# A change to a kernel

A Trainium2 kernel in raw Bass. Each change is traced through the code before it is run; then its result is given, and at the end why.

## The inputs

From the reference program:

~~~python
D_MODEL = 1024
BATCH = 1
SEQ = 256
DEPTH = 2
D_MIX = D_MODEL
SSD_INNER = D_MODEL // 2
SSD_HEAD_DIM = 64
SSD_HEADS = SSD_INNER // SSD_HEAD_DIM
SSD_GROUPS = 2
SSD_HEADS_PER_GROUP = SSD_HEADS // SSD_GROUPS
SSD_STATE = 64
SSD_CONV = 4
SSD_CHUNK = 128
SSD_CONV_DIM = SSD_INNER + 2 * SSD_GROUPS * SSD_STATE
DT_MIN = 0.001
DT_MAX = 0.1
MLA_HEADS = 4
MLA_Q_RANK = D_MODEL // 4
MLA_KV_RANK = D_MODEL // 8
MLA_NOPE = 64
MLA_ROPE = 32
MLA_V = 64
MLA_OUT = MLA_HEADS * MLA_V
MLA_SCALE = (MLA_NOPE + MLA_ROPE) ** -0.5
MLA_Q_BLOCK = 128
ROPE_THETA = 10000.0
GM_GROUPS = 4
GM_GROUP_DIM = 64
GM_WIDTH = GM_GROUPS * GM_GROUP_DIM
GM_CHUNK = 128
IN_SIZES = (SSD_INNER, SSD_INNER, SSD_GROUPS * SSD_STATE, SSD_GROUPS * SSD_STATE, SSD_HEADS,
            MLA_Q_RANK, MLA_KV_RANK, MLA_ROPE, GM_WIDTH, GM_WIDTH)
D_IN = sum(IN_SIZES)
D_FF = 2816
N_EXPERTS = 8
TOP_K = 2
DN_ALPHA = (2 * DEPTH) ** 0.25
DN_BETA = (8 * DEPTH) ** -0.25
LN_EPS = 1e-5
RMS_EPS = 1e-6
def setup_inputs(seed=0):
    out = dict(first_inputs(seed))
    for name, value in second_inputs(seed + 1).items():
        if name != "x":
            out[name + "_2"] = value
    return out
def setup_inputs(seed=0):
    import zlib
    import numpy as np
    out = dict(_drawn_inputs(seed))
    spreads = {}
    factors = {'ssd_conv_b': 3.813,
     'ssd_d': 4.956,
     'ssd_norm_w': 4.964,
     'mla_q_norm': 8.0,
     'mla_kv_norm': 8.0,
     'gm_ln_g': 8.0,
     'gm_ln_b': 8.0,
     'b_mod_2': 3.017,
     'norm_mix_2': 8.0,
     'moba_q_norm_2': 8.0,
     'moba_k_norm_2': 8.0,
     'moba_out_norm_2': 8.0,
     'diff_q_norm_2': 8.0,
     'diff_k_norm_2': 8.0,
     'diff_lambda_2': 4.617,
     'diff_subln_2': 8.0,
     'norm_ffn_2': 7.094}
    for name, (base, spread) in spreads.items():
        noise = np.random.default_rng([zlib.crc32(name.encode()), seed]).standard_normal(out[name].shape)
        drawn = base * np.exp(spread * noise) if base else spread * noise
        out[name] = __import__('jax').numpy.asarray(drawn.astype(out[name].dtype))
    for name, factor in factors.items():
        out[name] = (out[name] * factor).astype(out[name].dtype)
    return out
~~~

## The kernel

This version passes the check below. Parts that the changes do not touch are left out, as marked.

~~~python
from contextlib import ExitStack, nullcontext
import concourse.bass as bass
from concourse import mybir
F32 = mybir.dt.float32
I32 = mybir.dt.int32
F32R = mybir.dt.float32r
ALU = mybir.AluOpType
ACT = mybir.ActivationFunctionType
AXX = mybir.AxisListType.X
ALPHA = (2 * 2) ** 0.25
LAM_INIT = [0.2, 0.35550906759096926]
MLA_SCALE = 96 ** -0.5
NEG = -1e30
NS = 6
NH = 3
NG = 3
SLOT = 2048
C_ID, C_TRI, C_MASK, C_SM, C_IOTA, C_ROPE, C_INV, C_ONE = 0, 128, 256, 640, 768, 896, 960, 968
C_ALL = 1096
# ... lines 20 to 27 left out
    def last(self):
        return self.sem, self.n
class Counting:
    def wait_ge(self, sem, value):
        return self
    def then_inc(self, sem, by):
        return self
# ... lines 35 to 49 left out
        self.i, self.held = 0, [None] * len(self.tiles)
# ... lines 51 to 53 left out
        before, self.held[b] = self.held[b], key
        self.of_key[key] = self.tiles[b]
        return self.tiles[b], before
    def of(self, *key):
        return self.of_key.get(key, self.tiles[0])
def hybrid_kernel(nc, a, out):
    ctx = ExitStack()
    with ctx:
# ... lines 62 to 72 left out
        ring, ring_lo = zip(*[sb_over(f"ring{i}", [128, SLOT], f"ring_lo{i}") for i in range(NS)])
        ring_hi = [sb(f"ring_hi{i}", [128, SLOT], F32R) for i in range(NH)]
        X = sb("X", [128, 2, 1024])
# ... lines 76 to 78 left out
        YT, yl = sb_over("YT", [128, 8, 256], "yl")
        PT = sb("PT", [128, 4304])
        YK = sb("YK", [128, 2, 1024])
# ... lines 82 to 88 left out
        cst = sb("cst", [128, C_ALL])
        pA = sb("pA", [128, 82])
        pB = sb("pB", [128, 36])
# ... lines 92 to 94 left out
        csil = sb("csil", [128, 16])
        small = sb("small", [128, 2, 24])
# ... lines 97 to 100 left out
        dlam = PT[:, 0:512].rearrange("p (l c) -> p l c", l=2)
# ... lines 102 to 112 left out
        pos = sb("pos", [128, 2], I32)
# ... lines 114 to 120 left out
        sstat = sb("sstat", [128, 96])
        lam = sb("lam", [128, 4])
        bank = [ctx.enter_context(nc.psum_tensor(f"bank{i}", [128, 512], F32)) for i in range(8)]
        Y = [bank[0:2], bank[2:4]]
        R = Banks(bank[4:8])
        R2 = Banks(bank[1:4])
# ... lines 127 to 133 left out
        inv2 = cst[:, C_INV:C_INV + 8]
        ones = cst[:, C_ONE:C_ONE + 128]
        zc = PT[:, 0:1024].rearrange("p (t c) -> p t c", t=2)
        P1 = PT[:, 1024:2896].rearrange("p (t c) -> p t c", t=2)
        QKf = QK[:, :, :, :].rearrange("p a b c -> p (a b c)")
        qTm = QKf[0:96, 0:1024].rearrange("p (h c) -> p h c", h=4)
        kTm = QKf[0:96, 1024:2048].rearrange("p (h c) -> p h c", h=4)
# ... lines 141 to 146 left out
        xc = YTf[:, 0:6 * 259].rearrange("p (k c) -> p k c", k=6)
        xv = XNf[:, 0:1536].rearrange("p (k c) -> p k c", k=6)
        rows1 = QKf[:, 0:2048].rearrange("p (t c) -> p t c", t=2)
        xtok = YK[:, :, 0:512]
        xdt = YTf[:, 0:1024].rearrange("p (t c) -> p t c", t=2)
# ... lines 152 to 154 left out
        lat = P1[:, :, 8:392]
# ... lines 156 to 177 left out
        def stat(n, *name):
            if name not in columns:
                if column[0] + n > 256:
                    column[0] = 0
                columns[name] = st[:, column[0]:column[0] + n]
                column[0] += n
            return columns[name]
        def bc(v, shape):
            return v.to_broadcast(shape)
        def acc_of(j):
            return acc[:, 1024 * j:1024 * j + 1024]
        ED = [[v.rearrange("p (h l) -> p h l", h=8) for v in pair] for pair in ((gate[1][:, :], gate[2][:, :]), (acc_of(0), acc_of(1)))]
        plan, where = [], {}
        def block(key, *parts):
            where[key] = len(plan)
            plan.append((key, parts))
# ... lines 194 to 201 left out
        def mods(*which):
            return [(("mod", m, j, p), (kview(2, 1024), krows(mod_src(m)[256 * p:256 * p + 256, 1024 * j:1024 * j + 1024])))
                    for m, j in which for p in range(4)]
# ... lines 205 to 207 left out
        def rowblocks(key, w):
            return [((*key, i), (kview(2, 1024), krows(w[256 * i:256 * i + 256, :]))) for i in ((2, 3, 0, 1) if key[0] == "wout" else range(4))]
# ... lines 210 to 233 left out
        def weave(main, extra, lead=2, tail=1):
            res, e = [], 0
            for i, b in enumerate(main):
                res.append(b)
                upto = min(len(extra), max(0, -(-(i + 1 - lead) * len(extra) // (len(main) - lead - tail))))
                res += extra[e:upto]
                e = upto
            return res
        def put_blocks(blocks):
            for b in blocks:
# ... lines 244 to 251 stand in the diff
        put_blocks(weave(moe_blocks(), mods((4, 2)), 6, 6))
        IN_MOE = [(4, 2)]
        for l in range(2):
            win2 = [(("win2", l, i), (kview(8, 256), krows(a["w_in_2"][l][:, 256 * i:256 * i + 256]))) for i in range(12)]
# ... lines 256 to 262 stand in the diff
        STAGE = [("win", 0, 1280), ("ffn", 0, "w1", 0), ("win", 1, 1280), ("moe", 0, "w13", 0, 0),
                 ("win2", 0, 0), ("ffn2", 0, "w1", 0), ("win2", 1, 0), ("ffn2", 1, "w1", 0)]
        END = [("wout", 0, 1), ("ffn", 0, "w2", 10), ("wout", 1, 1), ("moe", 0, "w13", 0, 0),
               ("wout2", 0, 3), ("ffn2", 0, "w2", 10), ("wout2", 1, 3), ("ffn2", 1, "w2", 10)]
# ... lines 267 to 274 stand in the diff
                if j == 2:
# ... lines 276 to 289 left out
        main, many, few = Signals("main"), Signals("many"), Signals("few")
        s_acc, s_pool, s_drain = signal("acc"), signal("pool"), [signal("drain_" + e) for e in ("pe", "act", "dve")]
# ... lines 292 to 296 left out
        signals = [*main.all(), *many.all(), *few.all(), s_acc, s_pool, *s_drain, *s_ring, s_c2, s_cst, s_x, s_pa, s_pb, s_pd,
                   s_sm, s_ang, *s_rows.values(), s_ws, s_mla, s_out, *s_bias]
        counting = [True]
        def at(*name):
            if counting[0]:
                return main.act.sem, 0
            return when[name]
        def home(s, i):
# ... lines 305 to 310 stand in the diff
            for k in range(i + 2, i + look + 1):
                if k >= len(split) or (split[k][0:2] != split[i][0:2] and split[k][0] in ("win", "ffn", "win2", "ffn2")):
                    return min(k - 1, len(split) - 1)
            return min(i + look, len(split) - 1, moe0 + EARLY - 1 if i < moe0 else len(split))
        def tensor_program(pe):
# ... lines 316 to 321 left out
            def psum2(*key):
                ps, before = R2.take(key)
                if before is not None:
                    pe.wait_ge(*at("free", *before))
                return ps
# ... lines 327 to 334 left out
            def gemv(key):
                _, m, j, p = key
                w, ps = ring[where[key] % NS][:, :].rearrange("p (k c) -> p k c", k=2), Y[0][j]
                R.of_key["sum", m, j] = ps
                pe.wait_ge(*at("c silu"))
                pe.wait_ge(*at("arrived", where[key]))
                for k in range(2):
                    col = 2 * p + k + (0 if m < 4 else 8)
# ... lines 343 to 348 stand in the diff
                for i in range(8):
                    x = pe.matmul(ps[:, i:i + 1], v[:, 128 * i:128 * i + 128], ones[:, 0:1], start=False, stop=i == 7)
# ... lines 351 to 356 stand in the diff
                        pe.wait_ge(*at("acc", m, j))
                        for i in range(8):
                            x = pe.matmul(ps[:, i:i + 1], v[:, 128 * i:128 * i + 128], ones[:, 0:1], start=True, stop=True)
                        x.then_inc(*main.small(("sum", m, j)))
# ... lines 361 to 377 left out
            def out_block(name, l, i, y_free, first):
                summed(turn_of[name, l, i])
                pe.wait_ge(*at("y", name, l, i))
                if first:
                    for z in y_free:
                        pe.wait_ge(*at(*z))
                for t in range(2):
                    x = out_products(name, l, i, t, first, False)
                x.then_inc(*main.prod(("use", "main", (name, l, i))))
# ... lines 387 to 491 left out
            def mixer1(l, m):
# ... lines 493 to 540 left out
                def heads_turned():
                    for src, nm, ready in ((Qtok, "qT", "roped q"), (Ktok, "kT", "k tokens")):
                        for hp in range(2):
                            ps = psum(*M, nm, hp)
                            if hp == 0:
                                pe.wait_ge(*at(*M, ready))
                                if nm == "kT":
                                    pe.wait_ge(*at(*M, "kv tokens"))
                            for i in range(4):
                                h, t = 2 * hp + i // 2, i % 2
                                x = pe.transpose(ps[0:96, 128 * i:128 * i + 128], src[:, t, h, :], ident)
                            x.then_inc(*main.turn((*M, nm, "turned", hp)))
# ... lines 553 to 606 left out
                def spatial_weights():
# ... lines 608 to 611 left out
                    x.then_inc(*main.turn((*M, "ws turned")))
                def spatial():
                    ps = psum(*M, "gm")
                    pe.wait_ge(*at(*M, "wsT"))
                    pe.wait_ge(*at(*M, "gv", 1))
                    for c in range(2):
# ... lines 618 to 630 stand in the diff
                token_block(1792, 256)
                mla = attention((*M, "mla"), mla_heads(l))
                next(mla)
# ... lines 634 to 648 left out
                across_chunks()
                next(mla)
# ... lines 651 to 659 stand in the diff
                M = ("m2", l)
# ... lines 661 to 742 left out
            def moe_all():
                y_free = [("r", 2, t, h) for t in range(2) for h in range(2)]
                for e in range(8):
                    swiglu(many, ("moe", e), 3, y_free)
                    y_free = [("many", e, "kept", t, h) for t in range(2) for h in range(2)]
# ... lines 748 to 823 left out
            pe.wait_ge(*at("cst"))
            pe.wait_ge(*at("c rows"))
# ... lines 826 to 835 stand in the diff
            first_sum(1)
            pe.wait_ge(*at("pA rows"))
            x = pe.transpose(Y[1][1][:, 0:82], prmA[0:82, :], ident[0:82, 0:82])
            x.then_inc(*main.turn(("pA turned",)))
            pe.wait_ge(*at("pB rows"))
            pe.wait_ge(*at("pD"))
            x = pe.transpose(Y[1][0][:, 0:36], prmB[0:36, :], ident[0:36, 0:36])
            x.then_inc(*main.turn(("pB turned",)))
# ... lines 844 to 905 left out
        def scalar_program(act):
            done = [0]
            def high_halves(s, upto):
                while done[0] <= upto:
# ... lines 910 to 919 left out
                    act.activation(ring_hi[i % NH][:, 0:z], ring[n % NS][:, 0:z], ACT.Copy).then_inc(*s.hi(("hi", home(s, i), i)))
                    done[0] += 1
            def sd(name, ss):
                act.wait_ge(*at(*name, "var"))
                act.activation(ss, ss, ACT.Sqrt).then_inc(*main.act((*name, "sd")))
            def summed(place):
                for m, j in sums.get(place, []):
                    if j == 2:
                        for h in range(2):
# ... lines 929 to 935 stand in the diff
                act.activation(warm[:, :], ones[:, 0:1], ACT.Sqrt)
# ... lines 937 to 964 left out
            def mixed(M, steps, scale):
                for kk in steps:
                    if kk < 2:
                        act.wait_ge(*at(*M, "yT", "turned", kk))
                        ps = R.of(*M, "yT", kk)
                        for i in range(2):
                            x = act.activation(YT[:, 2 * kk + i, :], ps[:, 256 * i:256 * i + 256], ACT.Copy, scale=scale(2 * kk + i))
                            x.then_inc(*main.act())
                        main.act.when[("free", *M, "yT", kk)] = main.act.last()
                        act.wait_ge(*main.act.last())
                    else:
                        act.wait_ge(*at(*M, "yT", 2 * kk + 1))
                    act.activation(hh[:, 2 * kk:2 * kk + 2, :], YT[:, 2 * kk:2 * kk + 2, :], ACT.Copy).then_inc(*main.act((*M, "yh", kk)))
# ... lines 978 to 1028 left out
            def mixer1(l, m):
                M = ("m1", l)
                pc = 41 * l
                def token_block(c0, n):
# ... lines 1033 to 1036 left out
                    if c0 < 512:
                        act.activation(zc[:, :, c0:c0 + n], pv, ACT.Copy).then_inc(*main.act((*M, "z", c0), ("free", *M, "token", c0)))
                    else:
                        act.activation(P1[:, :, c0 - 1280:c0 - 1280 + n], pv, ACT.Copy).then_inc(*main.act((*M, "p1", c0), ("free", *M, "token", c0)))
                def feature_block(c0):
                    high_halves(main, ahead(turn_of["win", l, c0]))
                    summed(turn_of["win", l, c0])
                    ch = (c0 - 512) // 128
                    act.wait_ge(*at(*M, "feature", c0))
# ... lines 1046 to 1055 stand in the diff
                    for j, (k0, nk) in enumerate(((0, 2), (2, 1))):
                        act.wait_ge(*at(*M, "lat turned", j))
                        if j == 0 and l == 0:
                            act.wait_ge(*at("pA"))
# ... lines 1060 to 1065 left out
                def latents_projected():
                    for t in range(2):
                        act.wait_ge(*at(*M, "q", t))
                        ps = R.of(*M, "q", t)
                        act.activation(Qtok[:, t, :, :], ps[:, 0:384].rearrange("p (h c) -> p h c", h=4), ACT.Copy).then_inc(
                            *main.act((*M, "q tokens", t), ("free", *M, "q", t)))
                        act.wait_ge(*at(*M, "kv", t))
# ... lines 1073 to 1078 stand in the diff
                    act.wait_ge(*main.act.last())
                    act.activation(dt_, u_, ACT.Ln, bias=ones[:, 0:1]).then_inc(*main.act((*M, "ln")))
                    act.activation(sstat[:, 80:88], small[:, l, 8:16], ACT.Exp).then_inc(*main.act((*M, "rate")))
                def gates():
                    act.wait_ge(*main.act.last())
                    act.activation(G2[:, :, :], P1[:, :, 424:936], ACT.Gelu).then_inc(*main.act((*M, "gelu")))
# ... lines 1085 to 1108 left out
                def scale(kc):
                    return pA[:, pc + 30 + kc:pc + 31 + kc]
                def out_block(i):
                    high_halves(main, ahead(turn_of["wout", l, i]))
                    summed(turn_of["wout", l, i])
# ... lines 1114 to 1119 left out
                feature_block(768)
                latents_projected()
# ... lines 1122 to 1127 stand in the diff
                differences(1)
                next(mla)
# ... lines 1130 to 1137 left out
                next(mla)
                token_block(256, 256)
                next(mla)
# ... lines 1141 to 1149 stand in the diff
                out_block(1)
            def mixer2(l, m):
                M = ("m2", l)
                def project(i, dst, *waits):
# ... lines 1154 to 1160 left out
                def squares(gi):
                    act.wait_ge(*main.act.last())
                    if gi >= 2:
                        act.wait_ge(*at(*M, "roped", gi - 2))
                    s3 = qsq[:, 1024 * (gi % 2):1024 * (gi % 2) + 1024].rearrange("p (t c) -> p t c", t=2)
                    act.activation(s3, GB[:, gi % 2, :, :], ACT.Square).then_inc(*main.act((*M, "squares", gi)))
# ... lines 1167 to 1215 left out
                def scale(kc):
# ... lines 1217 to 1376 left out
        def vector_program(dve):
# ... lines 1378 to 1380 left out
            def settled():
                dve.wait_ge(*vec.last())
            def gemv(key):
                _, m, j, p = key
                w, v = ring[where[key] % NS][:, :].rearrange("p (k c) -> p k c", k=2), acc_of(j)
                if key == begins[m, j]:
                    dve.wait_ge(*at("bias", m, j))
                    if m == 0 and j == 0:
                        dve.wait_ge(*at("c silu"))
                dve.wait_ge(*at("arrived", where[key]))
                for k in range(2):
                    col = 2 * p + k + (0 if m < 4 else 8)
                    if key != begins[m, j] or k:
                        dve.wait_ge(*s_acc.last())
                    x = dve.scalar_tensor_tensor(v, w[:, k, :], csil[:, col:col + 1], v, ALU.mult, ALU.add)
                    x.then_inc(*s_acc(("mod used", m, j, p), ("acc", m, j)))
# ... lines 1397 to 1490 left out
            def mixed(M, steps, name, l, evac):
                for kk in steps:
                    if kk >= 2:
                        dve.wait_ge(*at(*M, "yT", "turned", kk))
                        ps = R.of(*M, "yT", kk)
                        for i in range(2):
                            x = evac(YT[:, 2 * kk + i, :], ps[:, 256 * i:256 * i + 256])
                            x.then_inc(*vec((*M, "yT", 2 * kk + i), ("free", *M, "yT", kk)))
                    z = slice(2 * kk, 2 * kk + 2)
                    dve.wait_ge(*at(*M, "yh", kk))
                    dve.tensor_tensor(yl[:, z, :], YT[:, z, :], hh[:, z, :].bitcast(F32), ALU.subtract).then_inc(*vec(("y", name, l, kk)))
# ... lines 1502 to 1515 left out
            def boundary(m, y_of, ready):
                def rows(t, h):
# ... lines 1518 to 1583 left out
                            dve.tensor_scalar(r[1], r[1], heads[i]["lam"], None, ALU.mult).then_inc(*vec())
# ... lines 1585 to 1598 left out
            def mixer1(l, m):
                M = ("m1", l)
                pc = 41 * l
# ... lines 1602 to 1604 left out
                def block(name, i):
                    low_halves(main, ahead(turn_of[name, l, i]))
                    summed(turn_of[name, l, i])
# ... lines 1608 to 1630 stand in the diff
                    for t in range(2):
                        dve.tensor_scalar(lat[:, t, 0:256], P1[:, t, 8:264], ssq[:, t:t + 1], None, ALU.mult)
                        x = dve.tensor_scalar(lat[:, t, 256:384], P1[:, t, 264:392], sskv[:, t:t + 1], None, ALU.mult)
                    x.then_inc(*vec((*M, "lat")))
                def roped():
# ... lines 1636 to 1644 left out
                    for t in range(2):
                        x = dve.tensor_copy(Ktok[:, t, :, 64:96], bc(P1[:, t, 392:424].unsqueeze(1), [128, 4, 32]))
# ... lines 1647 to 1657 stand in the diff
                    dve.wait_ge(*at(*M, "p1", 1280))
                    dve.tensor_tensor(v1_, P1[:, :, 0:8], bc(small[:, l, 0:8].unsqueeze(1), [128, 2, 8]), ALU.add).then_inc(*vec())
# ... lines 1660 to 1752 left out
                def across_chunks():
                    dve.wait_ge(*at(*M, "ecs"))
                    for g in range(2):
# ... lines 1756 to 1758 left out
                        dve.tensor_tensor(h4(xdt[:, 0, 256 * g:256 * g + 256]), h4(R.of(*M, "yo", g)[:, 0:256]), bc(ecs()[:, 4 * g:4 * g + 4].unsqueeze(2), [128, 4, 64]), ALU.mult).then_inc(
                            *vec(("free", *M, "yo", g)))
                    settled()
                    dve.tensor_tensor(xtok[:, 1, :], xtok[:, 1, :], xdt[:, 0, :], ALU.add).then_inc(*vec())
# ... lines 1763 to 1780 stand in the diff
                block("win", 1536)
# ... lines 1782 to 1792 left out
                mla = attention((*M, "mla"), mla_heads(l), MLA_SCALE)
# ... lines 1794 to 1811 left out
                across_chunks()
# ... lines 1813 to 1823 stand in the diff
                M = ("m2", l)
                def block(name, i):
                    summed(turn_of[name, l, i])
                    low_halves(main, ahead(turn_of[name, l, i]))
                def sums_of_squares(gi):
                    sq = qsq[:, 1024 * (gi % 2):1024 * (gi % 2) + 1024].rearrange("p (t h d) -> p t h d", t=2, h=8)
                    ss = stat(16, *M, "qk", gi)
                    dve.wait_ge(*at(*M, "squares", gi))
                    dve.tensor_reduce(ss.rearrange("p (t h) -> p t h", t=2), sq, AXX, ALU.add).then_inc(*vec())
                def normed(gi):
                    ss = stat(16, *M, "qk", gi)
# ... lines 1835 to 1854 left out
                def group_norm(name, c0, nh, scratch):
# ... lines 1856 to 1859 left out
                    ss = stat(2 * nh, *M, name + " ss")
# ... lines 1861 to 1873 left out
                def evac(dst, src):
                    return dve.tensor_scalar(dst, src, pB[:, 18 * l + 17:18 * l + 18], 1.0 - LAM_INIT[l], ALU.mult, ALU.mult)
# ... lines 1876 to 1958 left out
                dve.tensor_tensor(posm, ps[:, 0:16].rearrange("p (t c) -> p t c", t=2), picked, ALU.mult).then_inc(*vec(("free", "places")))
# ... lines 1960 to 1988 left out
            def moe_picked():
# ... lines 1990 to 2056 left out
                for j in range(89):
# ... lines 2058 to 2060 left out
                        turn(j - 1)
                    if j:
# ... lines 2063 to 2109 stand in the diff
            for t in range(2):
                spread(0, t, X, lambda t, h: ("x",))
            for t in range(2):
                normalized(0, t, X)
# ... lines 2114 to 2120 stand in the diff
                gemv(mods_left.pop(0))
# ... lines 2122 to 2149 left out
            begun, summed_up = done[0], (list(mods_left), s_acc.n)
# ... lines 2151 to 2180 left out
        def gpsimd_program(pool):
            def row(dst, src, landed):
                pool.dma_start(dst, src.partition_broadcast(128)).then_inc(*landed)
            def bias(m, *js):
                for j in js:
# ... lines 2186 to 2190 left out
                    src = a["ada_b"][m // 2, m % 2] if m < 4 else a["b_mod_2"][(m - 4) // 2, 3072 * (m % 2):3072 * (m % 2) + 3072]
# ... lines 2192 to 2203 left out
            def edges(l):
# ... lines 2205 to 2210 stand in the diff
                ln_rows(2 * l + 1, YK, a["post_ln_g"][l, 0], a["post_ln_b"][l, 0])
                pool.wait_ge(*at("Y", "wout", l, 1))
                ln_rows(2 * l + 2, YTr if l else rows1, a["post_ln_g"][l, 1], a["post_ln_b"][l, 1])
            pool.dma_start(pos[:, :], a["positions_2"][0].rearrange("(t p) -> p t", p=128), allow_slow_non_contiguous=True).then_inc(*s_ang())
# ... lines 2215 to 2220 stand in the diff
                row(small[:, l, 0:8], a["ssd_dt_bias"][l], s_sm())
                row(small[:, l, 8:16], a["ssd_a_log"][l], s_sm())
# ... lines 2223 to 2225 left out
            pool.dma_start(rtr[:, :, :], krows(a["moe_router"][0])).then_inc(*s_sm(("small",), ("router rows",)))
# ... lines 2227 to 2248 left out
        def sync_program(sp):
            def load(s, n):
                key, parts = plan[n]
                if n >= NS:
                    old = plan[n - NS][0]
# ... lines 2254 to 2260 stand in the diff
            sp.dma_start(cst[:, :], a["cst"]).then_inc(*s_cst(("cst",)))
            sp.dma_start(X[:, :, :], a["x"][0].rearrange("(t p) n -> p t n", p=128)).then_inc(*s_x(("x",)))
            for n in range(NS):
                load(main, n)
            def rows(tile, landed, r0, src):
                sp.dma_start(tile[r0:r0 + src.shape[0], 0:src.shape[1]], src).then_inc(*landed)
# ... lines 2267 to 2306 left out
        def _(e):
            sync_program(nc.sync)
        @blk.gpsimd
        def _(e):
            gpsimd_program(nc.gpsimd)
        @blk.scalar
        def _(e):
            scalar_program(nc.scalar)
        @blk.vector
        def _(e):
            vector_program(nc.vector)
        @blk.tensor
        def _(e):
# ... lines 2320 to 2326 left out
def _constants():
# ... lines 2328 to 2338 left out
    for t in range(2):
        ang = ((np.arange(128, dtype=np.float32) + 128 * t)[:, None] * inv[None, :]).astype(np.float32)
# ... lines 2341 to 2360 left out
~~~

## The check

Each version is built for the chip and then run in the instruction-level simulator with its race detector on. The run must end, and the outputs must be finite and agree with the reference within bounds. A version can fail by a data race, a semaphore race, a deadlock, NaN or inf, wrong values, a read of memory that it has not written, or a refusal by the build. The simulator fills memory that was never written with NaN and refuses most reads of bytes that still belong to an earlier tile.

## Change 1, to the kernel above

~~~diff
--- before.py
+++ after.py
@@ -244,8 +244,13 @@
                 block(*b)
         first_mods, first_win = mods((0, 0), (0, 1)), win_blocks(0)
         put_blocks(first_mods[:6] + first_win[:1] + first_mods[6:])
-        put_blocks(weave(first_win[1:] + rowblocks(("wout", 0), a["w_out"][0]), mods((0, 2), (1, 0), (1, 1)), 1))
-        ON_PE = [("mod", 0, 0, 0), ("mod", 0, 1, 0)]
+        own, next_ = mods((0, 2)), mods((1, 0), (1, 1))
+        for i, n in enumerate((0, 1, 1, 1, 1, 2, 2)):
+            put_blocks(first_win[1 + i:2 + i] + own[i:i + 1] + next_[:n])
+            next_ = next_[n:]
+        put_blocks(first_win[8:] + rowblocks(("wout", 0), a["w_out"][0]))
+        ON_PE = [("mod", 0, 0, 0), ("mod", 0, 1, 0)] + [("mod", 0, 2, p) for p in range(4)]
+        WHOLE = [("wout", l, i) for l in range(2) for i in (2, 3)]
         put_blocks(weave(ffn_blocks(("ffn", 0), a["ffn_w1"][0], a["ffn_w3"][0], a["ffn_w2"][0]),
                          mods((1, 2), (2, 0), (2, 1), (2, 2), (3, 0), (3, 1), (4, 0), (4, 1))))
         put_blocks(weave(win_blocks(1) + rowblocks(("wout", 1), a["w_out"][1]), mods((3, 2))))
@@ -256,7 +261,7 @@
             put_blocks(weave(win2, mods((5, 0), (5, 1)) if l == 0 else []) + rowblocks(("wout2", l), a["w_out_2"][l]))
             put_blocks(weave(ffn_blocks(("ffn2", l), a["w_gate_2"][l], a["w_up_2"][l], a["w_down_2"][l]),
                              mods((5, 2), (6, 0), (6, 1), (6, 2), (7, 0), (7, 1), (7, 2)) if l == 0 else []))
-        split = [key for key, _ in plan if key[0] != "mod"]
+        split = [key for key, _ in plan if key[0] != "mod" and key not in WHOLE]
         turn_of = {key: i for i, key in enumerate(split)}
         moe0, moe1 = turn_of["moe", 0, "w13", 0, 0], turn_of["moe", 7, "w2", 10]
         EARLY = 2
@@ -267,8 +272,11 @@
         sums = {}
         for m in range(8):
             for j in range(3):
+                if (m, j) == (0, 2):
+                    sums[turn_of["win", 0, 1024]] = [(0, 2)]
+                    continue
                 n = where["mod", m, j, 3]
-                i = 2 + next((turn_of[k] for k, _ in plan[n:] if k[0] != "mod"), len(split))
+                i = 2 + next((turn_of[k] for k, _ in plan[n:] if k in turn_of), len(split))
                 while i < len(split) and split[i][2] == "w3":
                     i += 1
                 need, place = turn_of[STAGE[m]], (m, "start")
@@ -305,6 +313,8 @@
             return s.part if moe0 + EARLY <= i <= moe1 else "main"
         def used_in(s, i):
             return s.part if moe0 <= i <= moe1 else "main"
+        def use_of(s, key):
+            return "use", "main" if key in WHOLE else used_in(s, turn_of[key]), key
         def tile_of(i):
             return ring_hi[i % NH], ring_lo[where[split[i]] % NS]
         def ahead(i, look=2):
@@ -343,6 +353,23 @@
                     for i in range(8):
                         x = pe.matmul(ps[:, i:i + 1], w[:, k, 128 * i:128 * i + 128], csil[:, col:col + 1], start=p == 0 and k == 0 and i == 0, stop=False)
                 x.then_inc(*main.prod(("mod used", m, j, p)))
+            def first_gate(p):
+                key = "mod", 0, 2, p
+                w = ring[where[key] % NS][:, :].rearrange("p (k c) -> p k c", k=2)
+                for h in range(2):
+                    if p == 0:
+                        psum2("gatesum", 0, h)
+                pe.wait_ge(*at("arrived", where[key]))
+                for k in range(2):
+                    for h in range(2):
+                        x = pe.matmul(R2.of("gatesum", 0, h)[:, :], bc(csil[:, 2 * p + k:2 * p + k + 1], [128, 128]), w[:, k, 512 * h:512 * h + 512],
+                                      start=p == 0 and k == 0, stop=False)
+                x.then_inc(*main.prod(("mod used", 0, 2, p)))
+                if p == 3:
+                    pe.wait_ge(*at("bias", 0, 2))
+                    for h in range(2):
+                        x = pe.matmul(R2.of("gatesum", 0, h)[:, :], ones, acc_of(2)[:, 512 * h:512 * h + 512], start=False, stop=True)
+                        x.then_inc(*main.small(("gatesum", 0, h), ("sum", 0, 2)))
             def first_sum(j):
                 ps, v = Y[0][j], acc_of(j)
                 pe.wait_ge(*at("acc", 0, j))
@@ -351,6 +378,8 @@
                 x.then_inc(*main.small(("sum", 0, j)))
             def summed(place):
                 for m, j in sums.get(place, []):
+                    if (m, j) == (0, 2):
+                        continue
                     v = acc_of(j)
                     if j < 2:
                         ps = psum("sum", m, j)
@@ -618,13 +647,33 @@
                         for g in range(4):
                             x = pe.matmul(ps[:, 256 * c + 64 * g:256 * c + 64 * g + 64], wsT[:, g, :], G2[:, c, 256 + 64 * g:320 + 64 * g], start=True, stop=True)
                     x.then_inc(*main.small((*M, "gm")))
+                def whole_block(i, y_free, first):
+                    key = "wout", l, i
+                    w = ring[where[key] % NS]
+                    pe.wait_ge(*at("arrived", where[key]))
+                    pe.wait_ge(*at("y", *key))
+                    for z in y_free:
+                        pe.wait_ge(*at(*z))
+                    for t in range(2):
+                        for k in range(2):
+                            for h in range(2):
+                                c = 1024 * k + 512 * h
+                                x = pe.matmul(Y[t][h][:, :], YT[:, 2 * i + k, 128 * t:128 * t + 128], w[:, c:c + 512], start=first and k == 0, stop=False)
+                    x.then_inc(*main.prod(("use", "main", key)))
+                def gate_block(p):
+                    if l == 0:
+                        first_gate(p)
                 token_block(1280, 256)
                 token_block(1536, 256)
+                gate_block(0)
                 feature_block(512)
+                gate_block(1)
                 latents_turned()
                 feature_block(768)
+                gate_block(2)
                 latents_projected()
                 feature_block(1024)
+                gate_block(3)
                 decays()
                 differences(0)
                 heads_turned()
@@ -651,9 +700,9 @@
                 spatial()
                 late = [[(*M, "mla"), (*M, "gated")]] * 2
                 to_features((*M, "yT"), YK, late, range(2, 4))
-                out_block("wout", l, 2, [(*M, "mla")] + [("free", *key) for key in R2.held if key], True)
+                whole_block(2, [(*M, "mla")] + [("free", *key) for key in R2.held if key], True)
                 R2.start()
-                out_block("wout", l, 3, [], False)
+                whole_block(3, [], False)
                 to_features((*M, "yT"), YK, [[(*M, "ssd")]] * 2, range(2))
                 last_blocks("wout", l, 0, 1)
             def mixer2(l, m):
@@ -826,10 +875,10 @@
             ps = psum("c")
             x = pe.transpose(ps[:, 0:16], prmC[0:16, :], ident[0:16, 0:16])
             x.then_inc(*main.turn(("c turned",)))
+            gemv(ON_PE[0])
             pe.wait_ge(*at("pD rows"))
             x = pe.transpose(Y[1][0][:, 0:80], prmD[0:80, :], ident[0:80, 0:80])
             x.then_inc(*main.turn(("pD turned",)))
-            gemv(ON_PE[0])
             to_features(("h", 0), XN, [[("xn", 0, 0)], [("xn", 0, 1)]])
             gemv(ON_PE[1])
             first_sum(0)
@@ -929,7 +978,7 @@
                             act.wait_ge(*at("gatesum", m, h))
                             if h == 0 and m >= NG:
                                 act.wait_ge(*at("r", m - NG, 1, 1))
-                            ps = R.of("gatesum", m, h)
+                            ps = R2.of("gatesum", 0, h) if m == 0 else R.of("gatesum", m, h)
                             act.activation(gate[m % NG][:, 512 * h:512 * h + 512], ps[:, :], ACT.Identity, bias=(ones[:, 0:1] if m < 4 else 0.0)).then_inc(
                                 *main.act(("gate", m, h), ("free", "gatesum", m, h)))
             def roots_next():
@@ -1046,10 +1095,24 @@
                     ps = R.of(*M, "feature", c0)
                     act.activation(xc[:, ch:ch + 2, 3:259], ps[:, :].rearrange("p (k c) -> p k c", k=2), ACT.Copy).then_inc(
                         *main.act((*M, "xc", ch), ("free", *M, "feature", c0)))
+                    if c0 == 512:
+                        act.wait_ge(*at(*M, "edges"))
+                        act.wait_ge(*at("x", m, 1))
+                        act.wait_ge(*at("pA"))
+                    act.wait_ge(*main.act.last())
+                    for k in (ch, ch + 1):
+                        act.activation(xv[:, k, :], xc[:, k, 0:256], ACT.Identity, bias=pA[:, pc + 24 + k:pc + 25 + k], scale=pA[:, pc + k:pc + k + 1]).then_inc(
+                            *main.act((*M, "conv begun", k)))
                     for k in (ch, ch + 1):
                         act.wait_ge(*at(*M, "conv", k))
                         act.activation(xv[:, k, :], xv[:, k, :], ACT.Silu).then_inc(*main.act((*M, "xv", k)))
                 def latents():
+                    act.wait_ge(*main.act.last())
+                    for c0, n, s0 in ((8, 256, 88), (264, 128, 90)):
+                        for t in range(2):
+                            x = act.activation(PT[:, 2896 + 256 * t:2896 + 256 * t + n], P1[:, t, c0:c0 + n], ACT.Square, accum_out=sstat[:, s0 + t:s0 + t + 1])
+                            x.then_inc(*main.act((*M, "lat squares")))
+                            act.wait_ge(*main.act.last())
                     sd((*M, "q lat"), sstat[:, 88:90])
                     sd((*M, "kv lat"), sstat[:, 90:92])
                 def latents_turned():
@@ -1073,6 +1136,24 @@
                         kvv = R.of(*M, "kv", t)[:, :].rearrange("p (h c) -> p h c", h=4)
                         act.activation(Ktok[:, t, :, 0:64], kvv[:, :, 0:64], ACT.Copy).then_inc(*main.act())
                         act.activation(Vtok[:, t, :, :], kvv[:, :, 64:128], ACT.Copy).then_inc(*main.act((*M, "kv tokens"), ("free", *M, "kv", t)))
+                def heads_turned():
+                    for nm, dst in (("qT", qTm), ("kT", kTm)):
+                        act.wait_ge(*at(*M, nm, "turned", 1))
+                        act.activation(dst[:, 2:4, :], R.of(*M, nm, 1)[0:96, :].rearrange("p (h c) -> p h c", h=2), ACT.Copy).then_inc(
+                            *main.act((*M, nm, 1), ("free", *M, nm, 1)))
+                def squares():
+                    ss = stat(4, *M, "ssd")
+                    act.wait_ge(*at(*M, "gated y"))
+                    for t in range(2):
+                        for g in range(2):
+                            c = slice(256 * g, 256 * g + 256)
+                            x = act.activation(xdt[:, t, c], xtok[:, t, c], ACT.Square, accum_out=ss[:, 2 * t + g:2 * t + g + 1])
+                    x.then_inc(*main.act((*M, "ssd squares")))
+                def late_features():
+                    act.wait_ge(*at(*M, "yT", "turned", 3))
+                    for i in range(2):
+                        x = act.activation(YT[:, 6 + i, :], R.of(*M, "yT", 3)[:, 256 * i:256 * i + 256], ACT.Copy)
+                    x.then_inc(*main.act(("y", "wout", l, 3), ("free", *M, "yT", 3)))
                 def time_steps():
                     act.wait_ge(*at(*M, "-|v|"))
                     act.activation(u_, u_, ACT.Exp).then_inc(*main.act((*M, "u")))
@@ -1122,6 +1203,7 @@
                 feature_block(1024)
                 decays()
                 differences(0)
+                heads_turned()
                 token_block(1792, 256)
                 mla = attention((*M, "mla"), mla_heads(l), MLA_SCALE)
                 next(mla)
@@ -1141,9 +1223,8 @@
                 next(mla)
                 act.wait_ge(*at(*M, "z", 256))
                 act.activation(zc, zc, ACT.Silu).then_inc(*main.act((*M, "z silu")))
-                mixed(M, range(2, 4), scale)
-                out_block(2)
-                out_block(3)
+                late_features()
+                squares()
                 sd((*M, "ssd"), stat(4, *M, "ssd"))
                 mixed(M, range(2), scale)
                 out_block(0)
@@ -1608,23 +1689,17 @@
                 def feature_block(c0):
                     block("win", c0)
                     ch = (c0 - 512) // 128
-                    dve.wait_ge(*at(*M, "xc", ch))
-                    dve.wait_ge(*at(*M, "edges"))
                     for k in (ch, ch + 1):
+                        dve.wait_ge(*at(*M, "conv begun", k))
                         def col(j):
                             return pA[:, pc + 6 * j + k:pc + 6 * j + k + 1]
-                        dve.tensor_scalar(xv[:, k, :], xc[:, k, 0:256], col(0), col(4), ALU.mult, ALU.add).then_inc(*vec())
                         for j in range(1, 4):
-                            settled()
+                            if j > 1:
+                                settled()
                             dve.scalar_tensor_tensor(xv[:, k, :], xc[:, k, j:j + 256], col(j), xv[:, k, :], ALU.mult, ALU.add).then_inc(*vec((*M, "conv", k)))
                 def latents():
-                    sq = PT[:, 2896:3664].rearrange("p (t c) -> p t c", t=2)
                     ssq, sskv = sstat[:, 88:90], sstat[:, 90:92]
-                    dve.wait_ge(*at(*M, "p1", 1536))
-                    dve.tensor_tensor(sq, P1[:, :, 8:392], P1[:, :, 8:392], ALU.mult).then_inc(*vec())
-                    settled()
-                    dve.tensor_reduce(ssq, sq[:, :, 0:256], AXX, ALU.add)
-                    dve.tensor_reduce(sskv, sq[:, :, 256:384], AXX, ALU.add).then_inc(*vec())
+                    dve.wait_ge(*at(*M, "lat squares"))
                     rstd((*M, "q lat"), ssq, 256, 1e-6)
                     rstd((*M, "kv lat"), sskv, 128, 1e-6)
                     settled()
@@ -1647,11 +1722,9 @@
                     x.then_inc(*vec((*M, "k tokens")))
                 def heads_turned():
                     for nm, dst in (("qT", qTm), ("kT", kTm)):
-                        for hp in range(2):
-                            dve.wait_ge(*at(*M, nm, "turned", hp))
-                            ps = R.of(*M, nm, hp)
-                            dve.tensor_copy(dst[:, 2 * hp:2 * hp + 2, :], ps[0:96, :].rearrange("p (h c) -> p h c", h=2)).then_inc(
-                                *vec((*M, nm, hp), ("free", *M, nm, hp)))
+                        dve.wait_ge(*at(*M, nm, "turned", 0))
+                        dve.tensor_copy(dst[:, 0:2, :], R.of(*M, nm, 0)[0:96, :].rearrange("p (h c) -> p h c", h=2)).then_inc(
+                            *vec((*M, nm, 0), ("free", *M, nm, 0)))
                 def time_steps():
                     if l == 0:
                         dve.wait_ge(*at("small"))
@@ -1763,18 +1836,18 @@
                 def outputs():
                     settled()
                     dve.wait_ge(*at(*M, "z silu"))
-                    dve.tensor_tensor(xtok[:, :, :], xtok[:, :, :], zc, ALU.mult).then_inc(*vec())
-                    settled()
-                    dve.tensor_tensor(xdt[:, :, :], xtok[:, :, :], xtok[:, :, :], ALU.mult).then_inc(*vec())
+                    dve.tensor_tensor(xtok[:, :, :], xtok[:, :, :], zc, ALU.mult).then_inc(*vec((*M, "gated y")))
                     ss = stat(4, *M, "ssd")
-                    settled()
-                    dve.tensor_reduce(ss, xdt[:, :, :].rearrange("p t (g d) -> p (t g) d", g=2), AXX, ALU.add).then_inc(*vec())
+                    dve.wait_ge(*at(*M, "ssd squares"))
                     rstd((*M, "ssd"), ss, 256, 1e-6)
                     settled()
                     dve.tensor_tensor(YK[:, :, 0:512].rearrange("p t (g d) -> p t g d", g=2), xtok[:, :, :].rearrange("p t (g d) -> p t g d", g=2),
                                       bc(ss.rearrange("p (t g) -> p t g", t=2).unsqueeze(3), [128, 2, 2, 256]), ALU.mult).then_inc(*vec((*M, "ssd")))
-                def evac(dst, src):
-                    return dve.tensor_copy(dst, src)
+                def late_features():
+                    dve.wait_ge(*at(*M, "yT", "turned", 2))
+                    for i in range(2):
+                        x = dve.tensor_copy(YT[:, 4 + i, :], R.of(*M, "yT", 2)[:, 256 * i:256 * i + 256])
+                    x.then_inc(*vec(("y", "wout", l, 2), ("free", *M, "yT", 2)))
                 block("win", 1280)
                 layer_rows(m, rows1, (0,))
                 time_steps()
@@ -1813,11 +1886,9 @@
                 next(mla)
                 attended()
                 spatial()
-                mixed(M, range(2, 4), "wout", l, evac)
-                block("wout", 2)
+                late_features()
                 outputs()
-                block("wout", 3)
-                mixed(M, range(2), "wout", l, evac)
+                mixed(M, range(2), "wout", l, None)
                 block("wout", 0)
                 block("wout", 1)
             def mixer2(l, m):
@@ -2063,47 +2134,6 @@
                         down(j - 1)
                 scatter(7, 0)
                 scatter(7, 1)
-            def angles():
-                ang, kk_, rr_ = (PT[:, 512 + 16 * i:528 + 16 * i].rearrange("p (t c) -> p t c", t=2) for i in range(3))
-                posf = PT[:, 572:574]
-                TWO_PI, MAGIC, PI = 6.283185307179586, 12582912.0, 3.1415925
-                C1, C2 = 6.28125, 0.0019350051879882812
-                dve.wait_ge(*at("angles' rows"))
-                dve.tensor_copy(posf[:, :], pos[:, :]).then_inc(*vec())
-                settled()
-                for t in range(2):
-                    x = dve.tensor_scalar(ang[:, t, :], inv2, posf[:, t:t + 1], None, ALU.mult)
-                x.then_inc(*vec())
-                settled()
-                dve.tensor_scalar(kk_[:, :, :], ang[:, :, :], 1.0 / TWO_PI, None, ALU.mult).then_inc(*vec())
-                settled()
-                dve.tensor_scalar(kk_[:, :, :], kk_[:, :, :], MAGIC, None, ALU.add).then_inc(*vec())
-                settled()
-                dve.tensor_scalar(kk_[:, :, :], kk_[:, :, :], MAGIC, None, ALU.subtract).then_inc(*vec())
-                for cc in (C1, C2, TWO_PI - C1 - C2):
-                    settled()
-                    dve.scalar_tensor_tensor(ang[:, :, :], kk_[:, :, :], -cc, ang[:, :, :], ALU.mult, ALU.add).then_inc(*vec())
-                settled()
-                dve.tensor_scalar(rr_[:, :, :], ang[:, :, :], -PI, PI, ALU.max, ALU.min).then_inc(*vec(("angles", 0)))
-                dve.tensor_scalar(ang[:, :, :], ang[:, :, :], TWO_PI / 4, None, ALU.add).then_inc(*vec())
-                settled()
-                dve.tensor_scalar(kk_[:, :, :], ang[:, :, :], PI, None, ALU.is_gt).then_inc(*vec())
-                settled()
-                dve.scalar_tensor_tensor(ang[:, :, :], kk_[:, :, :], -TWO_PI, ang[:, :, :], ALU.mult, ALU.add).then_inc(*vec())
-                settled()
-                dve.wait_ge(*at("sines"))
-                dve.tensor_scalar(rr_[:, :, :], ang[:, :, :], -PI, PI, ALU.max, ALU.min).then_inc(*vec(("angles", 1)))
-                for l in range(2):
-                    pr = PT[:, 640 + 128 * l:768 + 128 * l].rearrange("p (j d) -> p j d", j=2)
-                    dl = dlam[:, l, :].rearrange("p (j k d) -> p j k d", j=2, k=2)
-                    le = lam[:, 2:4] if l == 0 else posf[:, 0:2]
-                    dve.tensor_tensor(pr, dl[:, :, 0, :], dl[:, :, 1, :], ALU.mult).then_inc(*vec())
-                    settled()
-                    dve.tensor_reduce(le, pr, AXX, ALU.add).then_inc(*vec(("lambda sums", l)))
-                    dve.wait_ge(*at("lambda exp", l))
-                    dve.tensor_tensor(lam[:, l:l + 1], le[:, 0:1], le[:, 1:2], ALU.subtract).then_inc(*vec())
-                    settled()
-                    dve.tensor_scalar(lam[:, l:l + 1], lam[:, l:l + 1], LAM_INIT[l], None, ALU.add).then_inc(*vec(("lambda", l)))
             def parameters(nm, dst, ps):
                 dve.wait_ge(*at(nm + " turned"))
                 dve.tensor_copy(dst[:, :], ps).then_inc(*vec((nm,)))
@@ -2114,7 +2144,6 @@
             parameters("pD", pD, Y[1][0][:, 0:80])
             for _ in range(3):
                 gemv(mods_left.pop(0))
-            angles()
             gemv(mods_left.pop(0))
             low_halves(main, 0)
             for _ in range(2):
@@ -2205,6 +2234,55 @@
                 if l:
                     pool.wait_ge(*at("Y", "wout", 0, 1))
                 pool.memset(xc[:, :, 0:3], 0.0).then_inc(*s_pool(("m1", l, "edges")))
+            def angles():
+                ang, kk_, rr_ = (PT[:, 512 + 16 * i:528 + 16 * i].rearrange("p (t c) -> p t c", t=2) for i in range(3))
+                posf = PT[:, 572:574]
+                TWO_PI, MAGIC, PI = 6.283185307179586, 12582912.0, 3.1415925
+                C1, C2 = 6.28125, 0.0019350051879882812
+                pool.wait_ge(*at("cst"))
+                pool.wait_ge(*at("angles' rows"))
+                pool.tensor_copy(posf[:, :], pos[:, :]).then_inc(*s_pool())
+                pool.wait_ge(*s_pool.last())
+                for t in range(2):
+                    x = pool.tensor_scalar(ang[:, t, :], inv2, posf[:, t:t + 1], None, ALU.mult)
+                x.then_inc(*s_pool())
+                pool.wait_ge(*s_pool.last())
+                pool.tensor_scalar(kk_[:, :, :], ang[:, :, :], 1.0 / TWO_PI, None, ALU.mult).then_inc(*s_pool())
+                pool.wait_ge(*s_pool.last())
+                pool.tensor_scalar(kk_[:, :, :], kk_[:, :, :], MAGIC, None, ALU.add).then_inc(*s_pool())
+                pool.wait_ge(*s_pool.last())
+                pool.tensor_scalar(kk_[:, :, :], kk_[:, :, :], MAGIC, None, ALU.subtract).then_inc(*s_pool())
+                for cc in (C1, C2, TWO_PI - C1 - C2):
+                    pool.wait_ge(*s_pool.last())
+                    pool.tensor_scalar(rr_[:, :, :], kk_[:, :, :], -cc, None, ALU.mult).then_inc(*s_pool())
+                    pool.wait_ge(*s_pool.last())
+                    pool.tensor_tensor(ang[:, :, :], ang[:, :, :], rr_[:, :, :], ALU.add).then_inc(*s_pool())
+                pool.wait_ge(*s_pool.last())
+                pool.tensor_scalar(rr_[:, :, :], ang[:, :, :], -PI, PI, ALU.max, ALU.min).then_inc(*s_pool(("angles", 0)))
+                pool.tensor_scalar(ang[:, :, :], ang[:, :, :], TWO_PI / 4, None, ALU.add).then_inc(*s_pool())
+                pool.wait_ge(*s_pool.last())
+                pool.tensor_scalar(kk_[:, :, :], ang[:, :, :], PI, None, ALU.is_gt).then_inc(*s_pool())
+                pool.wait_ge(*s_pool.last())
+                pool.tensor_scalar(kk_[:, :, :], kk_[:, :, :], -TWO_PI, None, ALU.mult).then_inc(*s_pool())
+                pool.wait_ge(*s_pool.last())
+                pool.tensor_tensor(ang[:, :, :], ang[:, :, :], kk_[:, :, :], ALU.add).then_inc(*s_pool())
+                pool.wait_ge(*s_pool.last())
+                pool.wait_ge(*at("sines"))
+                pool.tensor_scalar(rr_[:, :, :], ang[:, :, :], -PI, PI, ALU.max, ALU.min).then_inc(*s_pool(("angles", 1)))
+                for l in range(2):
+                    pr = PT[:, 640 + 128 * l:768 + 128 * l].rearrange("p (j d) -> p j d", j=2)
+                    dl = dlam[:, l, :].rearrange("p (j k d) -> p j k d", j=2, k=2)
+                    le = lam[:, 2:4] if l == 0 else posf[:, 0:2]
+                    pool.tensor_tensor(pr, dl[:, :, 0, :], dl[:, :, 1, :], ALU.mult).then_inc(*s_pool())
+                    for n in (32, 16, 8, 4, 2):
+                        pool.wait_ge(*s_pool.last())
+                        pool.tensor_tensor(pr[:, :, 0:n], pr[:, :, 0:n], pr[:, :, n:2 * n], ALU.add).then_inc(*s_pool())
+                    pool.wait_ge(*s_pool.last())
+                    pool.tensor_tensor(le.unsqueeze(2), pr[:, :, 0:1], pr[:, :, 1:2], ALU.add).then_inc(*s_pool(("lambda sums", l)))
+                    pool.wait_ge(*at("lambda exp", l))
+                    pool.tensor_tensor(lam[:, l:l + 1], le[:, 0:1], le[:, 1:2], ALU.subtract).then_inc(*s_pool())
+                    pool.wait_ge(*s_pool.last())
+                    pool.tensor_scalar(lam[:, l:l + 1], lam[:, l:l + 1], LAM_INIT[l], None, ALU.add).then_inc(*s_pool(("lambda", l)))
             def after_mixer1(l):
                 M = ("m1", l)
                 pool.wait_ge(*at(*M, "yT", "turned", 1))
@@ -2215,6 +2293,7 @@
             for l in range(2):
                 row(dlam[:, l, :], a["diff_lambda_2"][l].rearrange("j d -> (j d)"), s_ang(("angles' rows",)))
             bias(0, 0, 1, 2)
+            angles()
             pool.wait_ge(*at("arrived", where["mod", 0, 1, 3]))
             ln_rows(0, rows1, a["ln0_g"], a["ln0_b"])
             for l in range(2):
@@ -2254,7 +2333,7 @@
                     if old[0] == "mod":
                         sp.wait_ge(*at("mod used", *old[1:]))
                     else:
-                        sp.wait_ge(*at("use", used_in(s, turn_of[old]), old))
+                        sp.wait_ge(*at(*use_of(s, old)))
                 for view, src in parts:
                     sp.dma_start(view(ring[n % NS]), src).then_inc(*s_ring[n % NS](("arrived", n)))
             first, last = where["moe", 0, "w13", 0, 0] + NS, where["moe", 7, "w2", 10] + NS
~~~

### Trace

1. Hunks in order.
- Plan: mods (0,2) interleaved with `first_win`; `ON_PE` gains four keys; `WHOLE` names wout 2 and 3 of both layers.
- `split` and `sums`: whole blocks dropped; (0,2) summed at turn `win 0 1024`.
- `use_of`: release name for the ring.
- PE: `first_gate` (R2 banks, `csil`, `acc_of(2)`), `whole_block`, `gate_block`, `gemv(ON_PE[0])` earlier.
- ACT: gate read from R2, first conv tap, latent squares, half of `heads_turned`, ssd squares, YT 6 and 7.
- DVE: the matching work removed; `late_features` writes YT 4 and 5; `angles` removed.
- Pool: `angles` rewritten on `s_pool`.
- Sync: ring wait through `use_of`.

2. Plan count. Eight first mods and one win block take indices 0..8. The loop gives 9 win1536, 10 own0, 11 win512, 12 own1, 13 next, 14 win768, 15 own2, 16 next, 17 win1024, 18 own3. The counts (0,1,1,1,1,2,2) sum to 8, all of `next_`. P1's 936 columns need four blocks, so `first_win` has nine, and `first_win[8:]` is the last.

3. Does the ring stall PE? NS = 6, so index 15 needs 9 used, 16 needs 10 (own0, PE), 17 needs 11 (feature 512), 18 needs 12 (own1, PE). PE runs gate0 after 1536, gate1 after 512, gate2 after 768 and gate3 after 1024, so each release precedes its dependent load. Index 19 needs DVE's use of 13, but own3 does not need 19.

4. ACT and PE order at the gate. ACT's `feature_block(1024)` calls `summed`, waiting for `gatesum 0 h`, before it evacuates feature 1024. PE issues that feature block and then `gate_block(3)`. PE's feature 1024 needs its high half, which `high_halves(... ahead ...)` makes before `summed`. gate3 then needs own3 and `bias 0 2`; the pool issues `bias(0, 0, 1, 2)` before `angles()`. No cycle appears.

5. Gate banks. `R2 = Banks(bank[1:4])`, so h=0 and h=1 take banks 1 and 2 on a fresh rotation. Bank 1 held `sum 0 1`, bank 2 the pD and pB transposes. Could PE overwrite an unread one? The first take has no `before`. The features h used by the token blocks depend on the modulation sums, so bank 1 has been read. For pB, token 1536 needs a low half from DVE, whose printed preamble makes only `low_halves(main, 0)` before `block("win", 1280)`; that places the pB copy earlier if it stands in the preamble. The pB line itself is left out.

6. Gate arithmetic. `start=p == 0 and k == 0` opens each bank once; h=0 and h=1 lie in separate banks, so the Trainium skill's whole-bank clearing of written bits does no harm. The last product adds the bias with `ones` over 128 partitions. Columns 2p+k run 0..7, as m < 4 requires. The stationary operand is a broadcast fp32 [128,128]. ACT reads `R2.of("gatesum", 0, h)`, the taken key, and signals `("free", "gatesum", 0, h)`, which later takes of banks 1 and 2 wait for. `("sum", 0, 2)` remains for the reuse of `acc_of(2)`.

7. `whole_block`. The ring tile and YT are both F32. c = 1024k + 512h ends at 1536 + 512 = 2048 = SLOT. It waits for `arrived`, `y` and the R2 frees, then signals `("use", "main", key)`; sync takes the same name from `use_of`. `y` for block 2 comes from DVE and for block 3 from ACT. The `sums` lookup now tests `k in turn_of`, so no missing key is looked up there. DVE's calls for wout 2 and 3 and ACT's `out_block(2)` and `(3)` are gone too.

8. YT aliases. `xc` spans flat 0..1553; YT 4,5 span 1024..1535 and YT 6,7 span 1536..2047. ACT's overwrite of 1536..1553 follows its waits for every `conv`, after which no conv tap reads xc. `xdt` spans 0..1023, disjoint from both late writes. ACT's ssd squares into xdt wait for `gated y`, later in DVE's order than its reads of xdt.

9. Conv. ACT waits for `edges`, `("x", m, 1)`, `pA` and its own copies, then writes xv and signals `conv begun`. DVE waits per k before j=1 and settles before j=2 and 3. ACT waits for `conv` before Silu. The pool's edge bytes reach DVE through ACT's wait. The writer of `("x", m, 1)` is left out.

10. Latent squares. ACT wrote P1 and waits for its own last count. Scratch ends at 2896 + 256 + 256 = 3408, inside PT's 4304. Columns 88, 89, 90 and 91 get sums over 256 and 128 elements; DVE waits for the final `lat squares` count before `rstd`.

11. Heads. DVE writes heads 0,1 and ACT heads 2,3 of qTm and kTm, with distinct names. ACT's writes to QK overlay `rows1`; `qT turned` follows PE's wait for `roped q`, later on DVE than `layer_rows(m, rows1, (0,))`. Does attention wait for both halves? The names exist as `(nm, 0)` and `(nm, 1)` as before, but a reader waiting only for index 1 would no longer cover DVE's half. That consumer's lines are left out, so this remains a risk without a printed failure.

12. Pool `angles`. GPSIMD touches only SBUF, and its arithmetic is elementwise per partition, so the Trainium skill's warning about cores reading other cores' partitions does not apply; nearly every dependent step also waits on `s_pool.last()`. ang 512..527, kk 528..543, rr 544..559, posf 572..573 and pr 640..895 are disjoint. The split multiply and add gives the same reduction by C1, C2 and the remainder. `sines` protects rr before its second write. The fold 32,16,8,4,2 and the last add sum 64 values per j, and the output shape [128,2,1] matches.

13. Can ACT overwrite posf through zc (0..1023) while the pool still reads it for lambda 1? zc is written in the late token blocks, after ACT's `feature_block(512)` waited for `edges`. That increment is on `s_pool`, after `angles()`, so its count covers both lambdas.

14. Can the pool hang in `angles`? It needs cst, its own row DMAs, `sines` and `lambda exp`. The transfers issued after it include ln rows and small rows, whose printed DVE readers (`layer_rows`, `small`) are in mixer1. ACT's preamble order is left out; nothing printed makes it need those first.

15. The riskiest new access is PE's write of gate sums to banks 1 and 2, closed by the features' dependence and by the `free` names given to ACT's evacuation. The heads' split and the pB copy depend in part on unseen lines. No fault is established, so a pass is the forecast, with a data race as the main alternative.

Verdict before the run: it passes the check (chance of passing: 71 in 100).

### Result

The version failed with a data race.

~~~text
PsumBankConflict: PSUM bank conflict (core 0): PE WRITE(bank2) and the earlier DVE READ(bank2) both use PSUM bank 2, partitions 0-31, and nothing orders them: the earlier instruction is DVE instruction #42 and engine PE is only synchronized with DVE instructions through #39.
Prior Instruction I-7081 : DVE TensorCopy wait:S[s_main_turn]>=8 out=[dt.float32@pB_set:[[36, 128], [1, 36]]] in=[dt.float32@bank2_set:[[512, 128], [1, 36]]]  update:S[s_main_vec]++1
Current Instruction I-12652 :  PE Matmult out=[dt.float32@bank2_set:[[512, 128], [1, 512]]] in=[dt.float32@ring4_set+512:[[2048, 128], [1, 512]], dt.float32@csil_set:[[16, 128], [0, 128]]] start_tensor_calc=True stop_tensor_calc=False tile_size=(128, 128) tile_position=(0, 0) 
~~~

## Trying a fix

The message sets PE's write to bank2, the h=1 product of `first_gate(0)` (`ring4_set+512`, k=0), against DVE instruction #42, the copy of 36 columns from bank2 into `pB`. PE is ordered only after #39. `R2 = Banks(bank[1:4])` hands `("gatesum", 0, 1)` the bank that `Y[1][0]` names, and its first take has no `before`. The change's `gate_block(0)` writes there, while PE never waits for `("pB",)`; the low halves that step 5 relied on evidently come before that copy. PE needs that count before p=0's products. A wait in `first_gate` serves, after the token blocks; one at the transpose would hold `mixer1` too. Bank 1's product was issued first without complaint; `pA` sits in bank 3, which the gate does not take.

~~~diff
--- before.py
+++ after.py
@@ -356,4 +356,6 @@
             def first_gate(p):
                 key = "mod", 0, 2, p
+                if p == 0:
+                    pe.wait_ge(*at("pB"))
                 w = ring[where[key] % NS][:, :].rearrange("p (k c) -> p k c", k=2)
                 for h in range(2):
~~~

`parameters` signals `("pB",)` on the copy itself, so the wait orders every gate product after #42. The copy needs only PE's eighth turn, issued before `mixer1`, and its low number places it likely in DVE's preamble, so a deadlock is unlikely. No bank, space or increment changes. The run stopped early in layer 0; left-out readers of the split heads, of the latent scratch or of the whole blocks may still hide a second fault. Chance of passing: 75 in 100.

The patched version passed the check.

The run confirms that PE's wait for `("pB",)` closes the race and brings neither a deadlock nor another fault in the simulator; the patched version was not run on a chip. It cures the fault and keeps the whole change. That the low halves precede this copy, and that it likely stands in DVE's preamble, was guessed from left-out lines.

## Why change 1 failed

Two rotations or names over one PSUM bank share no record of its readers. `R2.take` knows only the holders in `R2`; on a first take `before` is None and `psum2` waits for nothing, although `Y` names the same bank. Some other wait must then order the new write after the reads made under the other name.

Before the change the sum of gate (0, 2) took no bank of `R2`: ACT read it through `R.of("gatesum", m, h)`, and `R = Banks(bank[4:8])` lies clear of the parameter transposes. The change moved it to `R2`, whose banks still served the preamble under `Y`.

The race could give wrong results on a chip. The Trainium skill's PSUM page says a TensorE write beside a VectorE read of one bank and quadrant raises `PSUM_COLLISION` and mostly returns wrong data. If the product came first, the parameters would be overwritten. Neither was run on a chip.

The trace in hindsight. Step 5 went wrong, and step 15 leaned on it. Step 5 named the right banks and even "the pD and pB transposes", then let the pB read close on "that places the pB copy earlier if it stands in the preamble". A conditional was used as an ordering: standing in the preamble does not put the copy before a low half that PE waits for.

The printed code already weakened it. The run from `parameters("pD", pD, Y[1][0][:, 0:80])` through `low_halves(main, 0)` shows no copy of pB, and the lines left out after it could make later low halves before that copy. No printed wait on PE between the pB transpose and `psum2("gatesum", 0, h)` names "pB".

Step 15 cited the `free` names of ACT's evacuation. Those guard later takes of the banks, not this first one.

To carry over. When a change makes a bank rotation's first use earlier, list each bank's readers under its other names; a first take with no `before` is safe only if the new write is ordered after all of those reads that share a quadrant with it, by a direct wait or through a chain of waits.
